# A change to a kernel

A Trainium2 kernel in raw Bass. Each change is traced through the code before it is run; then its result is given, and at the end why.

## The inputs

From the reference program:

~~~python
D_MODEL = 2048
BATCH = 1
SEQ = 256
DEPTH = 1
DEC_BATCH = 8
DEC_SEQ = 4
PAST_LEN = 2048
PAGE_SIZE = 128
HG_HEADS = 16
HG_KDIM = 128
HG_VDIM = D_MODEL // HG_HEADS
HG_CHUNK = 64
ML_HEADS = 8
ML_VDIM = D_MODEL // ML_HEADS
ML_QKDIM = ML_VDIM // 2
ML_CHUNK = 64
D_FF = ((8 * D_MODEL // 3 + 255) // 256) * 256
CONV_W = 3
EPS = 1e-6
HG_KW = HG_HEADS * HG_KDIM
HG_VW = HG_HEADS * HG_VDIM
ML_QKW = ML_HEADS * ML_QKDIM
ML_VW = ML_HEADS * ML_VDIM
IN_SPLITS = (HG_KW, HG_KW, HG_VW, HG_VW, ML_QKW, ML_QKW, ML_VW, ML_HEADS, ML_HEADS, ML_VW, D_MODEL, D_MODEL)
D_IN = sum(IN_SPLITS)
kernel_name = 'hgrn2_mlstm_convffn_adaln_step'
_drawn_inputs = setup_inputs
def setup_inputs(seed: int = 0) -> dict:
    key = jax.random.key(seed)
    ks = jax.random.split(key, 24)
    nrm = lambda k, shape, s: jax.random.normal(k, shape, jnp.float32) * s
    D = D_MODEL
    return {
        'x_prompt': nrm(ks[0], (BATCH, SEQ, D), 1.0),
        'x_sample': nrm(ks[1], (DEC_BATCH, DEC_SEQ, D), 1.0),
        'c_prompt': nrm(ks[2], (BATCH, D), 1.0),
        'c_sample': nrm(ks[3], (DEC_BATCH, D), 1.0),
        'state_hgrn': nrm(ks[4], (DEPTH, DEC_BATCH, HG_HEADS, HG_KDIM, HG_VDIM), 0.5),
        'state_mlstm_C': nrm(ks[5], (DEPTH, DEC_BATCH, ML_HEADS, ML_QKDIM, ML_VDIM), 0.5),
        'state_mlstm_n': nrm(ks[6], (DEPTH, DEC_BATCH, ML_HEADS, ML_QKDIM), 0.5),
        'state_mlstm_m': nrm(ks[7], (DEPTH, DEC_BATCH, ML_HEADS), 1.0),
        'state_conv': nrm(ks[8], (DEPTH, DEC_BATCH, CONV_W - 1, D_FF), 1.0),
        'ada_w': nrm(ks[9], (DEPTH, D, 6 * D), 0.5 * D ** -0.5),
        'ada_b': nrm(ks[10], (DEPTH, 6 * D), 0.02),
        'w_in': nrm(ks[11], (DEPTH, D, D_IN), D ** -0.5),
        'hg_lb_logits': nrm(ks[12], (DEPTH + 1, HG_KW), 0.1),
        'hg_norm_w': 1.0 + nrm(ks[13], (DEPTH, HG_VW), 0.02),
        'ml_i_bias': nrm(ks[14], (DEPTH, ML_HEADS), 0.1),
        'ml_f_bias': jnp.linspace(3.0, 6.0, ML_HEADS, dtype=jnp.float32)[None, :] + nrm(ks[15], (DEPTH, ML_HEADS), 0.1),
        'ml_norm_w': 1.0 + nrm(ks[16], (DEPTH, ML_VW), 0.02),
        'w_out': nrm(ks[17], (DEPTH, D, D), D ** -0.5),
        'conv_w': nrm(ks[18], (DEPTH, CONV_W, D_FF), CONV_W ** -0.5),
        'conv_b': nrm(ks[19], (DEPTH, D_FF), 0.02),
        'w_up': nrm(ks[20], (DEPTH, D, 2 * D_FF), D ** -0.5),
        'w_down': nrm(ks[21], (DEPTH, D_FF, D), D_FF ** -0.5),
        'final_norm_w': 1.0 + nrm(ks[22], (D,), 0.02),
    }
def setup_inputs(seed=0):
    import zlib
    import numpy as np
    out = dict(_drawn_inputs(seed))
    spreads = {}
    factors = {'hg_norm_w': 8.0, 'ml_norm_w': 8.0, 'conv_b': 8.0, 'final_norm_w': 2.829}
    for name, (base, spread) in spreads.items():
        noise = np.random.default_rng([zlib.crc32(name.encode()), seed]).standard_normal(out[name].shape)
        drawn = base * np.exp(spread * noise) if base else spread * noise
        out[name] = __import__('jax').numpy.asarray(drawn.astype(out[name].dtype))
    for name, factor in factors.items():
        out[name] = (out[name] * factor).astype(out[name].dtype)
    return out
~~~

## The kernel

This version passes the check below. Parts that the changes do not touch are left out, as marked.

~~~python
from contextlib import ExitStack
import numpy as np
import concourse.bass as bass
from concourse import mybir
F32 = mybir.dt.float32
F32R = mybir.dt.float32r
I32 = mybir.dt.int32
ALU = mybir.AluOpType
ACT = mybir.ActivationFunctionType
P = 128
D = 2048
KT = D // P
TP = 256
NS = 8
LS = 4
TS = NS * LS
T = TP + TS
TPAD = 3 * P
NB = 1 + NS
EPS = 1e-6
HH = 16
MH = 8
MV = 256
FF = 5632
FT = FF // P
CW = 3
SUB = 32
NSUB = TP // SUB
HSC = float(P) ** -0.5
NEG = -1.0e30
TINY = 1.0e-38
ROW_WK = 16
ROW_T = ROW_WK
CONST_ALL = 37
SEL_DONE = 11
X_FREE = 2
FREE = 1
LEAD = 3
RING = 4
KC = 4
CN = 256
C_HQ, C_HF, C_HI, C_HG = 0, 2048, 4096, 6144
C_MQ, C_MK, C_MV, C_MI, C_MF, C_MO = 8192, 9216, 10240, 12288, 12296, 12304
C_GA, C_GB = 14352, 16400
HG_KINDS = "sssa" * 12 + "ssss"
ML_KINDS = "sssa" + "sssassa" * 5 + "ssa" + "ss"
UP_KINDS = "sssasssasssasssassss"
THEN = "sss"
N_ADA1 = (0, 0, 0)
def ahead(base, i, chunks, pairs, split):
    return base[0] + i * chunks, base[1] + i * pairs, base[2] + i * split
def ada1_base(i):
    return ahead(N_ADA1, i, 8, 1, 0)
N_HG = (64, 8, 0)
def hg_base(i):
    return ahead(N_HG, i, len(HG_KINDS), 5, 40)
N_ML = hg_base(4)
def ml_base(i):
    return ahead(N_ML, i, len(ML_KINDS), 4, 32)
N_P1 = ml_base(4)
N_P2 = ahead(N_P1, 1, 24, 4, 24)
N_UP = ahead(N_P2, 1, 8, 4, 8)
def up2_base(i):
    return ahead(N_UP, i, len(UP_KINDS), 2, 16)
N_UP1 = up2_base(8)
def up1_base(i):
    return ahead(N_UP1, i, 8, 1, 8)
N_DOWN = up1_base(6)
def down_base(i):
    return ahead(N_DOWN, i, 44, 2, 44)
A_HG = 16
A_ML = A_HG + 4 * 3
A_UP = A_ML + 4 * 3
def before(kinds, k, kind):
    return kinds[:k].count(kind)
HG_DUE = {"tok": 1, "pt": 1, "state": 3, "ss": 6, "y": 6, "snew": 7, "out": 8}
HG_DUE_PE = {"tr": 0, "u": 2, "o": 5, "yT": 7}
ML_DUE = {"lr": 0, "mk": 2, "arg": 2, "dx": 4, "pm": 5, "mv": 6, "ss": 9, "f": 9, "rt": 10, "y": 10, "hh": 12, "c1": 13, "c2": 15}
ML_DUE_PE = {"qk": 1, "vT": 5, "num": 7, "yT": 11, "c1": 13, "c2": 14}
OUT_DUE = {"lr": 0, "mk": 2, "arg": 2, "dx": 3, "pm": 4, "mv": 5, "ss": 7, "f": 7, "rt": 8, "y": 8, "hh": 9, "c1": 10, "c2": 11}
OUT_DUE_PE = {"qk": 1, "vT": 4, "num": 6, "yT": 8, "c1": 10, "c2": 11}
HG_TURNS = (2, 11, 20, 29)
HG_TURNS_ML = (1, 8, 16, 23)
ML_TURNS = (0, 16)
OUT_TURNS = (0, 12)
def due_at(k, turns, due):
    return [(j, o) for j, first in enumerate(turns) for o in due if first + due[o] == k]
def in_order(turns, due):
    return sorted((first + due[o], j, list(due).index(o), o) for j, first in enumerate(turns) for o in due)
def build(nc, x_prompt, x_sample, c_prompt, c_sample, state_hgrn, state_mlstm_C, state_mlstm_n, state_mlstm_m,
          state_conv, ada_w, ada_b, w_in, hg_lb_logits, hg_norm_w, ml_i_bias, ml_f_bias, ml_norm_w, w_out,
          conv_w, conv_b, w_up, w_down, final_norm_w,
          y_prompt, y_sample, hg_p, hg_s, C_p, C_s, n_p, n_s, m_p, m_s, cv_p, cv_s):
    xT_spill = nc.dram_tensor("xT_spill", (P, KT * T), F32).ap()
    x1_spill = nc.dram_tensor("x1_spill", (P, KT * T), F32).ap()
    with ExitStack() as ctx:
        def sb(name, shape, dt=F32, stack=ctx):
            return stack.enter_context(nc.sbuf_tensor(name, shape, dt))
        def sem(name):
            return ctx.enter_context(nc.semaphore(name))
        raw = sb("raw", [P, RING, KC, CN])
        whi = sb("whi", [P, RING, KC, CN], F32R)
        wlo = sb("wlo", [P, RING, KC, CN], F32R)
        split = ExitStack()
        xh = sb("xh", [P, KT, T], F32R, stack=split)
        xl = sb("xl", [P, KT, T], F32R, stack=split)
        split.close()
        dno = sb("dno", [P, 4, T])
        sqd = sb("sqd", [P, 2, T])
        sqf = sb("sqf", [P, 2, T])
        sb("spare", [P, 8, T])
        x1f = sb("x1f", [P, KT, T])
        cs = sb("cs", [P, KT, 32])
        arows0 = sb("arows0", [P, CN])
        sel = sb("sel", [P, NB])
        mod = sb("mod", [P, 6 * KT, NB])
        par = sb("par", [P, 4, P])
        cst = sb("cst", [P, FT, NS * 2])
        ident = sb("ident", [P, P])
# ... lines 120 to 144 left out
        LR = sb("LR", [MH, 2 * T + TS + NS], stack=mixer)
        nnew = sb("nnew", [P, NB, MH], stack=mixer)
        ntok = sb("ntok", [NB * MH, P], stack=mixer)
        LRW = 2 * T + TS + NS
        EM = T + TS + NS
# ... lines 150 to 162 left out
        SQ = sb("SQ", [P, 3, 4, TPAD], stack=hg_mem)
        SG = sb("SG", [P, 2, 4, T], stack=hg_mem)
        WQ = sb("WQ", [P, 3, 4, TPAD], stack=hg_mem)
        WG = sb("WG", [P, 4, T], stack=hg_mem)
        X = sb("X", [P, 4, TPAD], stack=hg_mem)
        X2 = SG[:].rearrange("p a b t -> p (a b t)")[:, 0:4 * TPAD].rearrange("p (j t) -> p j t", t=TPAD)
        FR = sb("FR", [P, 4, 4, NSUB], stack=hg_mem)
        AC = sb("AC", [P, 4, 4, NSUB], stack=hg_mem)
        mid8 = sb("mid8", [P, 4, NSUB], stack=hg_mem)
        PT = sb("PT", [P, 3, P], stack=hg_mem)
        Vt = sb("Vt", [P, 3, P], stack=hg_mem)
        Kt = sb("Kt", [P, 3, P], stack=hg_mem)
        VM = sb("VM", [P, 2, P], stack=hg_mem)
        KH = sb("KH", [P, TPAD], stack=hg_mem)
        qs = sb("qs", [P, TP], stack=hg_mem)
        Qz = sb("Qz", [P, 4, 16], stack=hg_mem)
        Y = sb("Y", [P, 3, P], stack=hg_mem)
# ... lines 180 to 219 left out
        AB = 2 + TP + NS * (2 + LS)
# ... lines 221 to 227 left out
        last = ExitStack()
        yT = sb("yT", [P, KT, T], stack=last)
        ytm = sb("ytm", [P, 3, D], stack=last)
        last.close()
        ps = ctx.enter_context(nc.psum_tensor("ps", [P, 2, 2, 512], F32))
        R = ctx.enter_context(nc.psum_tensor("R", [P, 3, 512], F32))
        ab = ctx.enter_context(nc.psum_tensor("ab", [P, 512], F32))
# ... lines 235 to 255 left out
        hg = {n: sem("hg_" + n) for n in ("pad", "zero", "fs", "lf", "b", "bm", "exp", "qk", "fr", "cp", "vc", "ac", "sig", "gate",
                                          "kh", "vt", "sc", "kt", "tok", "pt", "vm", "u", "state", "s0", "o", "us", "ss", "rs",
                                          "scaled", "y", "yt", "snew", "out", "st")}
        ml = {n: sem("ml_" + n) for n in ("pad", "zero", "cp", "vc", "sig", "gate", "lr", "bc", "kT", "qk", "mk", "es", "arg",
                                          "dx", "pm", "qi", "vT", "mv", "vm", "c0", "n0", "num", "dn", "ss", "f", "rs", "cs", "y",
                                          "yt", "stp", "hh", "out", "st1", "c1", "cn", "st2", "c2", "st")}
        row_p = sem("row_p")
# ... lines 263 to 275 left out
        def known(eng, x):
            if not isinstance(x, int):
                eng.compute_val(x)
            return x
        def mid(a, n):
            return a.rearrange("p (a m) -> p a m", a=1).to_broadcast([a.shape[0], n, a.shape[1]])
        def rep_last(a, n):
            return a.rearrange("p (m a) -> p m a", a=1).to_broadcast([a.shape[0], a.shape[1], n])
        def rep3(a, n):
            return a.rearrange("p k (m a) -> p k m a", a=1).to_broadcast([a.shape[0], a.shape[1], a.shape[2], n])
        def seq(a, n):
            return a.rearrange("p (c t) -> p c t", t=n)
        def seq3(a, n):
            return a.rearrange("p k (c t) -> p k c t", t=n)
        def tok8(a):
            return a.rearrange("p (j e) -> p j e", e=32)[:, :, 0:2 * LS]
        def tok24(a):
            return a.rearrange("p (j r t) -> p j r t", r=8, t=LS)[:, :, 0:2, :]
        def by8(a):
            return a.rearrange("p (j e) -> p j e", e=2 * LS)
        def by24(a):
            return a.rearrange("p (j r t) -> p j r t", r=2, t=LS)
        def u_of(c):
            b = c % 4 % 3
            s = c // 4 + 2 * (c % 4 // 3)
            return R[:, b, P * s:P * (s + 1)]
        def hg_cols(i):
            return [c + 512 * i + 256 * u for c in (C_HQ, C_HF, C_HI, C_HG, C_GA) for u in range(2)]
        def ml_cols(i):
            return [C_MQ + 256 * i, C_MK + 256 * i] + [c + 512 * i + 256 * u for c in (C_MV, C_MO, C_GB) for u in range(2)]
# ... lines 306 to 310 left out
            def slot_free(N, k, kinds, tail):
                if k >= RING:
                    old, split = kinds[k - RING], before(kinds, k - RING + 1, "s")
                else:
                    old, split = tail[k], -tail[k + 1:].count("s")
                if old == "s":
                    sp.wait_ge(lo_done, N[2] + split)
                else:
                    sp.wait_ge(used, N[0] + k - RING + 1 + FREE)
            def load(k, view, kt, col):
                sp.dma_start(raw[:, k % RING], view[:, kt:kt + KC, bass.ds(col, CN)]).then_inc(landed[k % RING], 16)
            def stage(N, kinds, tail, view, cols, a0=None, length=4, kt0=0):
                for k, kind in enumerate(kinds):
                    slot_free(N, k, kinds, tail)
                    if kind == "s":
                        q = before(kinds, k, "s")
                        load(k, view, kt0 + KC * (q % length), cols[q // length])
                    else:
                        e = before(kinds, k, "a")
                        load(k, ada_v, KC * (e % 4), CN * (a0 + e // 4))
            def ada1_stage(i, first=False):
                for k in range(8):
                    if not first or k >= RING:
                        sp.wait_ge(used, ada1_base(i)[0] + k - RING + 1 + FREE)
                    load(k, ada_v, KC * (k % 4), 512 * i + CN * (k // 4))
            def hg_stage(i, tail):
                stage(hg_base(i), HG_KINDS, tail, win_v, hg_cols(i), A_HG + 3 * i)
            def ml_stage(i, tail):
                stage(ml_base(i), ML_KINDS, tail, win_v, ml_cols(i), A_ML + 3 * i)
            def down_stage(i):
                stage(down_base(i), "s" * 44, "ssss", down_v, [1024 * i + CN * u for u in range(4)], length=11)
# ... lines 342 to 370 left out
            sp.wait_ge(spill_1, 16)
        @block.tensor
        def _(pe):
            mm = nc.tensor.matmul
            def tr(out, in_):
                return nc.tensor.transpose(out, in_, ident[0:in_.shape[0], 0:in_.shape[0]])
            def nothing():
                return iter(())
            def drain(steps):
                for _ in steps:
                    pass
            def chunk(c, k, first, last, bank, hi, lo, kt0, steps, half=None):
                pe.wait_ge(lo_done, c)
                s = k % RING
                for kk in range(KC):
                    if half is not None and kk % 2 == 0:
                        pe.wait_ge(xlo, half + kk // 2)
                    for m in range(2):
                        cols = slice(P * m, P * (m + 1))
                        o = ps[:, bank, m, 0:T]
                        mm(o, whi[:, s, kk, cols], hi[:, kt0 + kk, :], start=first and kk == 0, stop=False)
                        mm(o, whi[:, s, kk, cols], lo[:, kt0 + kk, :], start=False, stop=False)
                        x = mm(o, wlo[:, s, kk, cols], hi[:, kt0 + kk, :], start=False, stop=last and kk == KC - 1)
                        if kk == KC - 1 and m == 1:
                            x.then_inc(used, 1)
                    next(steps, None)
            def ada_chunk(c, k, first, last, acc, kt0):
                s = k % RING
                pe.wait_ge(landed[s], 4 * c + 16 * (k // RING + 1))
                for kk in range(KC):
                    x = mm(acc[32 * kk:32 * kk + 32, 0:CN], cs[:, kt0 + kk, :], raw[:, s, kk, :], start=first, stop=last)
                x.then_inc(used, 1)
            def ada_turn(n, half, acc):
                pe.wait_ge(ada_rows, n + 1)
                for m in range(2):
                    x = mm(acc[:, CN + NB * m:CN + NB * (m + 1)], arows[half][:, P * m:P * (m + 1)], sel[:, :], start=True, stop=True)
                x.then_inc(ada_cols, 1)
            now = [0]
            def turns(order, step, head, i):
                for k, j, _, o in order:
                    while now[0] < k:
                        yield
                    yield from step(j, o, head + j, i)
            def stream(N, kinds, a0=None, steps=None, length=4, kt0=0, xparts=None, halves=None):
                steps = nothing() if steps is None else steps
                for k, kind in enumerate(kinds):
                    if kind == "s":
                        q = before(kinds, k, "s")
                        now[0] = q
                        b, s = q // length, q % length
                        if s == 0:
                            pe.wait_ge(bank_free[b % 2], N[1] + b // 2 + FREE)
                        if xparts is not None and b == 0:
                            pe.wait_ge(xlo, xparts + s + 1)
                        chunk(N[2] + q + 1, k, s == 0, s == length - 1, b % 2, xh, xl, kt0 + KC * s, steps, halves if q == 0 else None)
                    else:
                        e = before(kinds, k, "a")
                        if e % 4 == 0:
                            pe.wait_ge(ada_free, a0 - A_HG + e // 4 + FREE)
                        ada_chunk(N[0], k, e % 4 == 0, e % 4 == 3, ab, KC * (e % 4))
                    if k >= 2 and kinds[k - 2] == "a" and before(kinds, k - 1, "a") % 4 == 0:
                        ada_turn(a0 + before(kinds, k - 1, "a") // 4 - 1, 0, ab)
                drain(steps)
            def ada1_stream(i, hook=None):
                for k in range(8):
                    b, s = k // 4, k % 4
                    if s == 0:
                        pe.wait_ge(bank_free[b], ada1_base(i)[1] + FREE)
                    ada_chunk(ada1_base(i)[0], k, s == 0, s == 3, ps[:, b, 0, :], KC * s)
                    if s == 1 and b:
                        ada_turn(2 * i, 0, ps[:, 0, 0, :])
                    if hook is not None:
                        hook(k)
                ada_turn(2 * i + 1, 1, ps[:, 1, 0, :])
            pe.sem_inc(used, FREE)
            pe.wait_ge(const, 4)
            pe.wait_ge(ld_c, 32)
            pe.wait_ge(c_silu, 1)
            for kt in range(KT):
                x = tr(ab[:, NB * kt:NB * (kt + 1)], ctm[0:NB, P * kt:P * (kt + 1)])
            x.then_inc(c_t, 1)
            pe.wait_ge(ld_par, 16 * 9)
            for t, r in enumerate((128, 92, 88, 108)):
                x = tr(R[:, 2, P * t:P * t + r], partm[0:r, t, :])
            x.then_inc(par_t, 1)
            pe.wait_ge(const, SEL_DONE)
            pe.wait_ge(c_c, 1)
            pe.wait_ge(ld_x, 48)
            for i in range(4):
                def hook(k, i=i):
                    if k % 2:
                        kt = 4 * i + k // 2
                        pe.wait_ge(x_c, kt + X_FREE - 1)
                        for tt in range(3):
                            w = P if tt < 2 else TS
                            x = tr(R[:, k // 2 % 2, P * tt:P * tt + w], xtm[0:w, tt, P * kt:P * (kt + 1)])
                        x.then_inc(x_t, 1)
                ada1_stream(i, hook)
            pe.wait_ge(ld_conv, 16)
            for g in range(2):
                if g == 0:
                    pe.wait_ge(par_c, 1)
                    pe.wait_ge(c_c, 1)
                for ft in range(22 * g, 22 * g + 22):
                    x = tr((R[:, 2, :] if g == 0 else ab)[:, 16 * (ft - 22 * g):16 * (ft - 22 * g) + 16], cvr[:, P * ft:P * (ft + 1)])
                x.then_inc(cv_t, 1)
            pe.wait_ge(x_c, KT + X_FREE)
            pe.wait_ge(x_sum, KT)
            mm(R[:, 0, 0:T], ones[:, :], lnms[:, :], start=True, stop=True).then_inc(ms_done, 1)
            with pe.Fori(4, 8) as i:
                ada1_stream(i)
            pe.wait_ge(gw_lo, 1)
            pe.wait_ge(rs_done, 2)
            for g in range(2):
                for kt in range(KT):
                    pe.wait_ge(xlo, kt // KC + 1)
                    cols = slice(MH * g, MH * (g + 1))
                    o = R[0:MH, g, 0:T]
                    mm(o, gwh[:, kt, cols], xh[:, kt, :], start=kt == 0, stop=False)
                    mm(o, gwh[:, kt, cols], xl[:, kt, :], start=False, stop=False)
                    x = mm(o, gwl[:, kt, cols], xh[:, kt, :], start=False, stop=kt == KT - 1)
            x.then_inc(gmm, 1)
            def hg_step(j, o, n, i):
                q, k, v = WQ[:, 0, j, :], WQ[:, 1, j, :], WQ[:, 2, j, :]
                if o == "tr":
                    pe.wait_ge(hg["vc"], i + 1)
                    pe.wait_ge(hg["snew"], n + FREE)
                    for t in range(3):
                        x = tr(R[:, 1, P * t:P * (t + 1)], v[:, P * t:P * (t + 1)])
                    x.then_inc(hg["vt"], 1)
                    yield
                    pe.wait_ge(hg["cp"], 2 * (i + 1))
                    for t in range(3):
                        x = mm(R[:, 0, P * t:P * (t + 1)], k[:, P * t:P * (t + 1)], q[:, P * t:P * (t + 1)], start=True, stop=True)
                        if t == 2:
                            x.then_inc(hg["sc"], 1)
                        if t:
                            yield
                    pe.wait_ge(hg["kh"], 4 * (n + 1))
                    pe.wait_ge(hg["out"], n + FREE)
                    for t in range(3):
                        x = tr(R[:, 2, P * t:P * (t + 1)], KH[:, P * t:P * (t + 1)])
                    x.then_inc(hg["kt"], 1)
                    yield
                if o == "u":
                    pe.wait_ge(hg["tok"], 2 * (n + 1))
                    pe.wait_ge(hg["pt"], n + 1)
                    for c in (0, 1, 2, 4, 5, 6, 3, 7):
                        r = slice(SUB * (c % 4), SUB * (c % 4 + 1))
                        if c == 3:
                            pe.wait_ge(hg["u"], 3 * n + 2)
                        x = mm(u_of(c), Kt[r, c // 4, :], Vt[r, c // 4, :], start=True, stop=True)
                        if c in (2, 6, 7):
                            x.then_inc(hg["u"], 1)
                            yield
                if o == "o":
                    pe.wait_ge(hg["state"], 8 * (n + 1))
                    for t in range(2):
                        mm(R[:, 2, P * t:P * (t + 1)], PT[:, t, :], Vt[:, t, :], start=t == 0, stop=False, skip_group_check=True)
                    yield
                    mm(R[:, 2, TP:TPAD], PT[:, 2, :], Vt[:, 2, :], start=False, stop=False, skip_group_check=True)
                    for c in range(1, NSUB):
                        r = slice(SUB * (c % 4), SUB * (c % 4 + 1))
                        mm(R[r, 2, P * (c // 4):P * (c // 4 + 1)], qs[:, SUB * c:SUB * (c + 1)], Sst[:, c - 1, :], start=False, stop=False, skip_group_check=True)
                        if c == 3:
                            yield
                    yield
                    pe.wait_ge(hg["s0"], 16 * (n + 1))
                    for r in range(2):
                        for g in range(4):
                            x = mm(R[32 * g:32 * g + 2 * LS, 2, TP:TPAD], Qz[:, g, LS * r:LS * r + 2 * LS], S0[:, 2 * g + r, :], start=False, stop=r == 1, skip_group_check=True)
                    x.then_inc(hg["o"], 1)
                    yield
                    pe.wait_ge(hg["vm"], n + 1)
                    for g in range(4):
                        r = slice(32 * g, 32 * g + 32)
                        if g == 2:
                            pe.wait_ge(hg["us"], 2 * n + 1)
                        x = mm(R[:, g % 2, TP * (g // 2):TP * (g // 2 + 1)], Kt[r, 2, :], VM[r, :, :].rearrange("p a b -> p (a b)"), start=True, stop=True)
                        if g % 2:
                            x.then_inc(hg["us"], 1)
                            yield
                if o == "yT":
                    pe.wait_ge(hg["y"], n + 1)
                    for t in range(3):
                        x = tr(R[:, 2, P * t:P * (t + 1)], Y[:, t, :])
                    x.then_inc(hg["yt"], 1)
                    yield
            def ml_step(j, o, n, i):
                q, k = mWQ[:, j, :], mWQ[:, 2 + j, :]
                if o == "qk":
                    pe.wait_ge(ml["lr"], n + 1)
                    pe.wait_ge(ml["c2"], n + FREE)
                    mm(R[:, 0, 0:EM], ones8[:, :], mLR[:, :], start=True, stop=True).then_inc(ml["bc"], 1)
                    yield
                    pe.wait_ge(ml["cp"], 2 * (i + 1))
                    for t in range(3):
                        x = tr(R[:, 1, P * t:P * (t + 1)], k[:, P * t:P * (t + 1)])
                    x.then_inc(ml["kT"], 1)
                    yield
                    mm(R[:, 2, 0:TP], k[:, 0:P], q[:, 0:TP], start=True, stop=True)
                    yield
                    mm(R[:, 2, TP:TPAD], k[:, P:TP], q[:, P:TP], start=True, stop=True)
                    mm(R[:, 2, TPAD:4 * P], k[:, TP:TPAD], q[:, TP:TPAD], start=True, stop=True).then_inc(ml["qk"], 1)
                    yield
                if o == "vT":
                    pe.wait_ge(ml["vc"], i + 1)
# ... lines 578 to 580 left out
                    for t in range(3):
                        for v in range(2):
                            x = tr(R[:, t // 2, MV * (t % 2) + P * v:MV * (t % 2) + P * (v + 1)], mWQ[:, 4 + 2 * j + v, P * t:P * (t + 1)])
                        if t == 2:
                            x.then_inc(ml["vT"], 1)
                        if t:
                            yield
                if o == "num":
                    pe.wait_ge(ml["mv"], 2 * (n + 1))
                    pe.wait_ge(ml["pm"], n + 1)
                    pe.wait_ge(ml["qi"], n + 1)
                    mm(R[:, 0, 0:MV + 1], pm[:, 0:P], mV[:, 0, :], start=True, stop=True)
                    yield
                    mm(R[:, 1, 0:MV + 1], pm[:, P:TP], mV[:, 0, :], start=True, stop=False)
                    yield
                    mm(R[:, 1, 0:MV + 1], pm[:, TP:TPAD], mV[:, 1, :], start=False, stop=True)
                    yield
                    mm(R[:, 2, 0:MV + 1], pm[:, TPAD:4 * P], mV[:, 2, :], start=True, stop=False, skip_group_check=True)
                    yield
                    pe.wait_ge(ml["c0"], 16 * (n + 1))
                    pe.wait_ge(ml["n0"], n + 1)
                    for r in range(2):
                        for g in range(4):
                            x = mm(R[32 * g:32 * g + 2 * LS, 2, 0:MV + 1], mQz[:, g, LS * r:LS * r + 2 * LS], C0[:, 2 * g + r, :], start=False, stop=r == 1, skip_group_check=True)
                        if r:
                            x.then_inc(ml["num"], 1)
                        yield
                if o == "yT":
                    pe.wait_ge(ml["y"], n + 1)
                    for v in range(2):
                        for t in range(3):
                            x = tr(R[:, v, P * t:P * (t + 1)], mY[:, t, P * v:P * (v + 1)])
                        x.then_inc(ml["yt"], 1)
                        yield
                    for t in range(2):
                        mm(R[:, 2, 0:MV + 1], mK[:, t, :], mV[:, t, :], start=t == 0, stop=t == 1)
                        yield
                    mm(R[:, 2, MV + NS:MV + 2 * NS], mK[:, 2, :], bmask[:, :, :].rearrange("p a b -> p (a b)"), start=True, stop=True).then_inc(ml["stp"], 1)
                    yield
                if o == "c1":
                    pe.wait_ge(ml["hh"], 4 * (n + 1))
# ... lines 622 to 625 left out
                    x.then_inc(ml["st1"], 1)
                    yield
                if o == "c2":
                    pe.wait_ge(ml["c1"], n + 1)
# ... lines 630 to 632 left out
                    x.then_inc(ml["st2"], 1)
                    yield
            pe.wait_ge(cv_c, 2)
            stream(hg_base(0), HG_KINDS, A_HG)
# ... lines 637 to 639 left out
            for g, r in enumerate((8, 13, 14)):
                for t in range(2):
                    tr(R[:, 0, 32 * g + MH * t:32 * g + MH * (t + 1)], merged[0:MH, r, P * t:P * (t + 1)])
                x = tr(R[:, 0, 32 * g + 2 * MH:32 * g + 3 * MH], rowpad[:, P * g:P * (g + 1)])
            x.then_inc(row_t, 1)
            pe.wait_ge(row_c, 3)
            with pe.Fori(0, 3) as i:
                stream(hg_base(i + 1), HG_KINDS, A_HG + 3 + 3 * i, turns(in_order(HG_TURNS, HG_DUE_PE), hg_step, 4 * i, i))
            stream(ml_base(0), ML_KINDS, A_ML, turns(in_order(HG_TURNS_ML, HG_DUE_PE), hg_step, 12, 3))
            pe.wait_ge(hg["out"], HH + FREE)
            with pe.Fori(0, 3) as i:
# ... lines 651 to 666 left out
            def down(i, g0=None):
                for u in range(4):
                    pe.wait_ge(bank_free[u % 2], down_base(i)[1] + u // 2 + FREE)
                    for s in range(11):
# ... lines 671 to 674 left out
                        if i == 0 and k % 2 == 0 and k < 22:
# ... lines 676 to 679 left out
                            for t in range(4):
                                x = tr(R[0:2 + NS * 2, 1 + g % 2, P * t:P * (t + 1)], tails[:, 4 * g + t, :])
                            x.then_inc(tl_t, 1)
            down(0)
# ... lines 684 to 688 left out
            for tt in range(3):
                w = P if tt < 2 else TS
                for g in range(4):
# ... lines 692 to 698 left out
                    for t in range(4):
                        x = tr(R[0:w, e % 3, P * t:P * (t + 1)], yT[:, 4 * g + t, P * tt:P * tt + w])
                    x.then_inc(y_t, 1)
        @block.scalar
        def _(act):
            A = nc.scalar.activation
            def hi(N, k):
                s = k % RING
                act.wait_ge(landed[s], 4 * N[0] + 16 * (k // RING + 1))
                act.wait_ge(used, N[0] + k - 3 + FREE)
                A(whi[:, s], raw[:, s], ACT.Copy).then_inc(hi_done, 1)
            def ada_rows_of(half, acc):
                A(arows[half][:, :], acc[:, 0:CN], ACT.Copy).then_inc(ada_rows, 1)
# ... lines 712 to 717 left out
            def row128(a):
                return a.rearrange("(r c) -> r c", c=P)
# ... lines 720 to 743 left out
            def root(nth, src, scale):
                act.wait_ge(ms_done, nth)
                if nth > 1:
                    act.wait_ge(xn_done, 4 * (nth - 1))
                A(lnms[:, :], src, ACT.Ln, bias=epsc[:, 0:1], scale=scale).then_inc(rs_done, 1)
                act.wait_ge(rs_done, 2 * nth - 1)
                A(rstd[:, :], lnms[:, :], ACT.Exp, scale=-0.5).then_inc(rs_done, 1)
            def modulate(nth, tmp, shift, scale):
                act.wait_ge(sc_one, nth)
                for g in range(4):
                    act.wait_ge(xn_done, 4 * (nth - 1) + g + 1)
                    for kt in range(4 * g, 4 * g + 4):
                        x = A(tmp[:, kt, 0:TP], tmp[:, kt, 0:TP], ACT.Identity, bias=mod[:, shift + kt, 0:1], scale=mod[:, scale + kt, 0:1])
                    x.then_inc(md_p, 1)
                    act.wait_ge(md_p, 4 * (nth - 1) + g + 1)
                    act.wait_ge(md_s, 2 * (4 * (nth - 1) + g + 1))
                    if g == 0 and nth == 2:
                        act.wait_ge(used, N_UP[0] + FREE)
                    A(xh[:, 4 * g:4 * g + 4, :], tmp[:, 4 * g:4 * g + 4, :], ACT.Copy).then_inc(xhi, 1)
            def ada1(i, with_x):
                for k in range(8):
                    if k % 4 == 3:
                        act.wait_ge(used, ada1_base(i)[0] + k + 1 + FREE)
                        ada_rows_of(k // 4, ps[:, k // 4, 0, :])
                    if with_x and k % 2:
                        j = k // 2
                        act.wait_ge(x_t, 4 * i + j + 1)
                        A(xT[:, bass.ds(4 * i + j, 1), :].rearrange("p a b -> p (a b)"), R[:, j % 2, 0:T], ACT.Copy).then_inc(x_c, 1)
                if with_x:
                    act.wait_ge(x_c, 4 * (i + 1) + X_FREE)
                    A(merged[:, bass.ds(4 * i, 4), :], xT[:, bass.ds(4 * i, 4), :], ACT.Square).then_inc(sq_done, 1)
# ... lines 775 to 805 left out
            def stream(N, kinds, evict=None, hook=None, each=None):
                for k, kind in enumerate(kinds):
                    if (kinds + THEN)[k + LEAD] == "s":
                        hi(N, k + LEAD)
                    n = before(kinds, k, kind)
                    if kind == "s" and hook is not None:
                        hook(n)
                    if n % 4 == 3 and (kind == "a" or evict is not None):
                        act.wait_ge(used, N[0] + k + 1 + FREE)
                        if kind == "s":
                            evict(n // 4, n // 4 % 2)
                        else:
                            ada_rows_of(0, ab)
                    if kind == "s" and each is not None:
                        each(k, n)
            def to_padded(dst, b):
                A(dst[:, :, 0:TP], ps[:, b, :, 0:TP], ACT.Copy)
                A(dst[:, :, TP:TPAD].rearrange("p m (j e) -> p m j e", e=32)[:, :, :, 0:2 * LS],
                  ps[:, b, :, TP:T].rearrange("p m (j e) -> p m j e", e=2 * LS), ACT.Copy).then_inc(bank_free[b], 1)
# ... lines 825 to 861 left out
            def hg_prologue(q, i):
                if q == 0:
                    for p in range(2):
                        act.wait_ge(bank_free[p], hg_base(i + 1)[1] + FREE)
                    act.wait_ge(hg["qk"], 5 * (i + 1))
                    act.wait_ge(hg["out"], 4 * i + FREE)
                    for a in range(2):
                        A(WQ[:, a], SQ[:, a], ACT.Copy).then_inc(hg["cp"], 1)
                if q == 1:
                    A(SG[:, 0], SG[:, 0], ACT.Silu).then_inc(hg["sig"], 1)
                    A(SG[:, 1], SG[:, 1], ACT.Sigmoid).then_inc(hg["sig"], 1)
            def hg_step(j, o, n, i):
                if o == "tok":
                    act.wait_ge(hg["vt"], n + 1)
                    A(Vt[:, :, :].rearrange("p a b -> p (a b)"), R[:, 1, 0:TPAD], ACT.Copy).then_inc(hg["tok"], 1)
                    act.wait_ge(hg["kt"], n + 1)
                    A(Kt[:, :, :].rearrange("p a b -> p (a b)"), R[:, 2, 0:TPAD], ACT.Copy).then_inc(hg["tok"], 1)
                if o == "ss":
                    act.wait_ge(hg["o"], n + 1)
                    for t in range(3):
                        A(sqj[:, t, :], R[:, 2, P * t:P * (t + 1)], ACT.Square, scale=HSC, accum_out=ss3[:, t:t + 1]).then_inc(hg["ss"], 1)
                    act.wait_ge(hg["ss"], 3 * (n + 1))
                    A(rs3[:, :], ss3[:, :], ACT.Sqrt, bias=epsc[:, 0:1]).then_inc(hg["rs"], 1)
            def ml_evict(i, first=False):
# ... lines 886 to 901 left out
            def ml_prologue(q, i):
                if q == 0:
                    for p in range(2):
                        act.wait_ge(bank_free[p], ml_base(i + 1)[1] + FREE)
                    act.wait_ge(ml["out"], 2 * i + FREE)
                    A(mWQ[:, 0:2, :], mSQ[:, 0:2, :], ACT.Copy, scale=HSC).then_inc(ml["cp"], 1)
                    A(mWQ[:, 2:4, :], mSQ[:, 2:4, :], ACT.Copy).then_inc(ml["cp"], 1)
                if q == 1:
                    A(mSG[:, :, :], mSG[:, :, :], ACT.Sigmoid).then_inc(ml["sig"], 1)
            def ml_step(j, o, n, i):
# ... lines 912 to 924 left out
                if o == "mv":
                    act.wait_ge(ml["vT"], n + 1)
                    A(mV[:, 0:2, 0:MV], R[:, 0, :].rearrange("p (a b) -> p a b", a=2), ACT.Copy).then_inc(ml["mv"], 1)
                    A(mV[:, 2, 0:MV], R[:, 1, 0:MV], ACT.Copy).then_inc(ml["mv"], 1)
                if o == "ss":
                    act.wait_ge(ml["num"], n + 1)
                    A(mdn[:, :].rearrange("p (a b) -> p a b", b=1), R[:, 0:3, MV:MV + 1], ACT.Abs).then_inc(ml["dn"], 1)
                    for t in range(3):
                        A(msqj[:, t, :], R[:, t, 0:MV], ACT.Square, scale=float(MV) ** -0.5, accum_out=mss[:, t:t + 1]).then_inc(ml["ss"], 1)
                if o == "rt":
                    act.wait_ge(ml["f"], 3 * (n + 1))
# ... lines 936 to 940 left out
            with act.Fori(0, 3) as i:
                def hook(q):
                    hg_prologue(q, i)
                    for j, o in due_at(q, HG_TURNS, HG_DUE):
                        hg_step(j, o, 4 * i + j, i)
                    hg_front(q, i + 1)
                stream(hg_base(i + 1), HG_KINDS, hg_evict(i + 1), hook)
            def hook(q):
                hg_prologue(q, 3)
                for j, o in due_at(q, HG_TURNS_ML, HG_DUE):
                    hg_step(j, o, 12 + j, 3)
            stream(ml_base(0), ML_KINDS, ml_evict(None, True), hook)
            act.wait_ge(hg["out"], HH + FREE)
            with act.Fori(0, 3) as i:
                def hook(q):
                    ml_prologue(q, i)
                    for j, o in due_at(q, ML_TURNS, ML_DUE):
                        ml_step(j, o, 2 * i + j, i)
# ... lines 959 to 963 left out
            def hook(k):
                ml_prologue(k, 3)
                for j, o in due_at(k, OUT_TURNS, OUT_DUE):
                    ml_step(j, o, 6 + j, 3)
# ... lines 968 to 973 left out
            def squares(k, n):
                if n % 2:
                    act.wait_ge(x1_a, n + 1)
                    A(mixo[:, 2 * n - 2:2 * n + 2, :], xT2[:, 2 * n - 2:2 * n + 2, :], ACT.Square).then_inc(x1_sq, 1)
# ... lines 978 to 1027 left out
        def _(dve):
            TT, TSC, STT = nc.vector.tensor_tensor, nc.vector.tensor_scalar, nc.vector.scalar_tensor_tensor
            def lo(N, k, kinds):
                s = k % RING
                dve.wait_ge(hi_done, N[2] + before(kinds, k + 1, "s"))
                TT(wlo[:, s], raw[:, s], whi[:, s].bitcast(F32), ALU.subtract).then_inc(lo_done, 1)
            for s in (bank_free[0], bank_free[1], ada_free, hg["snew"], hg["out"], ml["c2"], ff_conv, ff_lo):
                dve.sem_inc(s, FREE)
            nc.vector.memset(cs[:, :, :], 0.0).then_inc(c_zero, 1)
# ... lines 1037 to 1042 left out
            def ada_block(n, acc, freed):
                dve.wait_ge(ada_cols, n + 1)
                TT(mod[:, bass.ds(2 * n, 2), :], acc[:, CN:CN + 2 * NB].rearrange("p (m b) -> p m b", b=NB),
                   rep_last(bias_row[:, bass.ds(2 * n, 2)], NB), ALU.add).then_inc(freed, 1)
            def stream(N, kinds, a0=None, hook=None, each=None):
                for k, kind in enumerate(kinds):
                    if (kinds + THEN)[k + LEAD] == "s":
                        lo(N, k + LEAD, kinds + THEN)
                    if kind == "s" and hook is not None:
                        hook(before(kinds, k, "s"))
                    if k >= 2 and kinds[k - 2] == "a" and before(kinds, k - 1, "a") % 4 == 0:
                        ada_block(a0 + before(kinds, k - 1, "a") // 4 - 1, ab, ada_free)
                    if kind == "s" and each is not None:
                        each(k, before(kinds, k, "s"))
            def ada1_stream(i):
                for b in range(2):
                    ada_block(2 * i + b, ps[:, b, 0, :], bank_free[b])
# ... lines 1060 to 1085 left out
                def parts(g):
                    dve.wait_ge(xhi, (0 if nth == 1 else 9) + g + 1)
                    TT(xl[:, 4 * g:4 * g + 4, :], tmp[:, 4 * g:4 * g + 4, :], xh[:, 4 * g:4 * g + 4, :].bitcast(F32), ALU.subtract).then_inc(xlo, 1)
# ... lines 1089 to 1104 left out
            def row(ins):
                cnt[0] += 1
                ins.then_inc(row_d, 1)
                dve.wait_ge(row_d, cnt[0])
# ... lines 1109 to 1150 left out
            def hg_step(j, o, n, i):
                h = n
                if o == "pt":
                    count = known(dve, n + 1)
                    dve.wait_ge(const, CONST_ALL)
                    dve.wait_ge(hg["sc"], count)
                    nc.vector.copy_predicated(PT[:, :, :], hmask[:, :, :], R[:, 0, 0:TPAD].rearrange("p (a b) -> p a b", a=3)).then_inc(hg["pt"], 1)
                if o == "state":
                    dve.wait_ge(hg["u"], 3 * (n + 1))
                    dve.wait_ge(hg["ac"], i + 1)
                    dve.wait_ge(hg["st"], 32 * (n + 1))
                    nc.vector.tensor_copy(Sst[:, 0, :], u_of(0)).then_inc(hg["state"], 1)
                    for c in range(1, NSUB):
                        dve.wait_ge(hg["state"], 8 * n + c)
                        STT(Sst[:, c, :], Sst[:, c - 1, :], AC[:, 2, j, c:c + 1], u_of(c), ALU.mult, ALU.add).then_inc(hg["state"], 1)
                if o == "y":
                    dve.wait_ge(hg["rs"], 2 * n + 1)
                    nc.vector.reciprocal(rs3[:, :], rs3[:, :]).then_inc(hg["rs"], 1)
                    dve.wait_ge(hg["rs"], 2 * n + 2)
                    TT(Y[:, :, :], R[:, 2, 0:TPAD].rearrange("p (a b) -> p a b", a=3), rep_last(rs3[:, :], P), ALU.mult).then_inc(hg["y"], 1)
                if o == "snew":
                    dve.wait_ge(hg["us"], 2 * (n + 1))
                    dve.wait_ge(hg["scaled"], n + 1)
                    s = S0[:, :, :].rearrange("p (a b r) v -> p a b (r v)", b=2, r=2)
                    TT(s, s, R[:, 0:2, :].rearrange("p b (a v) -> p a b v", a=2), ALU.add).then_inc(hg["snew"], 1)
                if o == "out":
                    dve.wait_ge(hg["yt"], n + 1)
# ... lines 1178 to 1182 left out
            def ml_step(j, o, n, i):
# ... lines 1184 to 1196 left out
                if o == "f":
# ... lines 1198 to 1202 left out
                    dve.wait_ge(ml["f"], 3 * n + 2)
                    dve.wait_ge(ml["ss"], 3 * (n + 1))
                    STT(md2[:, :], mss[:, :], TINY, md2[:, :], ALU.max, ALU.add).then_inc(ml["f"], 1)
                if o == "y":
# ... lines 1207 to 1233 left out
            with dve.Fori(0, 3) as i:
                def hook(q):
                    for j, o in due_at(q, HG_TURNS, HG_DUE):
                        hg_step(j, o, 4 * i + j, i)
                    hg_front(q, i + 1)
                stream(hg_base(i + 1), HG_KINDS, A_HG + 3 + 3 * i, hook)
            def hook(k):
                for j, o in due_at(k, HG_TURNS_ML, HG_DUE):
                    hg_step(j, o, 12 + j, 3)
            stream(ml_base(0), ML_KINDS, A_ML, hook)
# ... lines 1244 to 1246 left out
                def hook(k):
                    for j, o in due_at(k, ML_TURNS, ML_DUE):
                        ml_step(j, o, 2 * i + j, i)
                stream(ml_base(i + 1), ML_KINDS, A_ML + 3 + 3 * i, hook)
            def parts(a, b, n):
                dve.wait_ge(xhi, n)
                TT(xl[:, a:b, :], merged[:, a:b, :], xh[:, a:b, :].bitcast(F32), ALU.subtract).then_inc(xlo, 1)
            for g in range(3):
                parts(4 * g, 4 * g + 4, 4 + g + 1)
            def gate(u):
                return mod[:, 2 * KT + 2 * u:2 * KT + 2 * u + 2, :]
            def first_part(k, n):
                if n % 3 == 2:
                    u = n // 3
                    if u == 0:
                        dve.wait_ge(ml["cp"], 2 * 4)
                        dve.wait_ge(ml["vc"], 4)
                        dve.wait_ge(ml["gate"], 4)
                        dve.wait_ge(ada_free, 8 + FREE)
                    b, kt = u % 2, slice(2 * u, 2 * u + 2)
                    dve.wait_ge(used, N_P1[0] + k + 1 + FREE)
                    TT(mixo[:, kt, 0:TP], ps[:, b, :, 0:TP], gate(u)[:, :, 0:1].to_broadcast([P, 2, TP]), ALU.mult).then_inc(x1_m, 1)
                    TT(seq3(mixo[:, kt, TP:T], LS), seq3(ps[:, b, :, TP:T], LS), rep3(gate(u)[:, :, 1:NB], LS), ALU.mult).then_inc(bank_free[b], 1)
            def hook(k):
                for j, o in due_at(k, OUT_TURNS, OUT_DUE):
                    ml_step(j, o, 6 + j, 3)
# ... lines 1273 to 1275 left out
            def second_part(k, u):
                b, kt = u % 2, slice(2 * u, 2 * u + 2)
                dve.wait_ge(used, N_P2[0] + k + 1 + FREE)
                dve.wait_ge(x1_m, u + 1)
                dve.wait_ge(bank_free[b], N_P1[1] + u // 2 + 1 + FREE)
                for m in range(2):
                    STT(mixo[:, 2 * u + m, 0:TP], ps[:, b, m, 0:TP], gate(u)[:, m, 0:1], mixo[:, 2 * u + m, 0:TP], ALU.mult, ALU.add).then_inc(x1_p, 1)
                TT(seq3(x1s[:, b], LS), seq3(ps[:, b, :, TP:T], LS), rep3(gate(u)[:, :, 1:NB], LS), ALU.mult).then_inc(bank_free[b], 1)
                dve.wait_ge(bank_free[b], N_P2[1] + u // 2 + 1 + FREE)
                TT(mixo[:, kt, TP:T], mixo[:, kt, TP:T], x1s[:, b], ALU.add).then_inc(x1_p, 1)
# ... lines 1286 to 1342 left out
            for kt in range(KT):
                STT(yT[:, kt, :], x1f[:, kt, :], par[:, 1, 32 + kt:33 + kt], rstd[:, :], ALU.mult, ALU.mult).then_inc(y_w, 1)
            for e in range(1, 12, 2):
                dve.wait_ge(y_t, e + 1)
# ... lines 1347 to 1350 left out
        def _(pool):
            G, SEL = nc.gpsimd.tensor_tensor, nc.gpsimd.affine_select
# ... lines 1353 to 1355 left out
            def cst_(ins):
                cnt[0] += 1
                ins.then_inc(const, 1)
                pool.wait_ge(const, cnt[0])
# ... lines 1360 to 1416 left out
            def ready(s, count):
                count = known(pool, count)
                pool.wait_ge(const, CONST_ALL)
                pool.wait_ge(s, count)
            def hg_front(g):
                ready(hg["exp"], 3 * (g + 1))
                nc.gpsimd.tensor_copy(FR[:, 1], seq3(X2[:, :, 0:TP], SUB)[:, :, :, SUB - 1]).then_inc(hg["fr"], 1)
                nc.gpsimd.tensor_copy(FR[:, 3].rearrange("p h (j r) -> p h j r", r=2),
                                      X2[:, :, TP:TPAD].rearrange("p h (j r t) -> p h j r t", r=8, t=LS)[:, :, :, 0:2, LS - 1]).then_inc(hg["fr"], 1)
                ready(hg["fr"], 3 * g + 2)
                G(FR[:, 2], FR[:, 0], FR[:, 1], ALU.mult).then_inc(hg["fr"], 1)
            def hg_prologue(i):
                ready(hg["cp"], 2 * (i + 1))
                ready(hg["out"], 4 * i + FREE)
                nc.gpsimd.tensor_copy(WQ[:, 2], SQ[:, 2]).then_inc(hg["vc"], 1)
                ready(hg["fr"], 3 * (i + 1))
                nc.gpsimd.tensor_copy(AC[:, :, :, :], FR[:, :, :, :]).then_inc(hg["ac"], 1)
                ready(hg["ac"], i + 1)
            def hg_gate(i):
                ready(hg["sig"], 2 * (i + 1))
                G(WG[:, :, :], SG[:, 0], SG[:, 1], ALU.mult).then_inc(hg["gate"], 1)
            def hg_keys(j):
                q, k = WQ[:, 0, j, :], WQ[:, 1, j, :]
                G(seq(KH[:, 0:TP], SUB), seq(k[:, 0:TP], SUB), rep_last(AC[:, 1, j, :], SUB), ALU.mult).then_inc(hg["kh"], 1)
                G(tok24(KH[:, TP:TPAD]), tok24(k[:, TP:TPAD]), rep3(AC[:, 3, j, :].rearrange("p (j r) -> p j r", r=2), LS), ALU.mult).then_inc(hg["kh"], 1)
                G(seq(qs[:, :], SUB), seq(q[:, 0:TP], SUB), rep_last(AC[:, 0, j, :], SUB), ALU.mult).then_inc(hg["kh"], 1)
                nc.gpsimd.tensor_copy(Qz[:, :, :].rearrange("p j (r e) -> p j r e", e=8)[:, :, :, 0:LS], tok24(q[:, TP:TPAD])).then_inc(hg["kh"], 1)
            def hg_load(n):
                ready(hg["st"], 32 * (n + 1))
                pool.dma_start(S0[:, :, :], state_hgrn[0].rearrange("b h k v -> h k b v")[bass.ds(n, 1)].rearrange("o k b v -> (o k) b v")).then_inc(hg["s0"], 16)
            def hg_heads(i, n0, front=None):
# ... lines 1448 to 1454 left out
                for j in range(4):
                    n = n0 + j
                    ready(hg["tok"], 2 * (n + 1))
                    G(VM[:, :, :], mid(Vt[:, 2, :], 2), rep_last(rmask[:, :], P), ALU.mult).then_inc(hg["vm"], 1)
                    if j == 2 and front is not None:
# ... lines 1460 to 1470 left out
            def ml_prologue(i):
                ready(ml["cp"], 2 * (i + 1))
                ready(ml["out"], 2 * i + FREE)
                nc.gpsimd.tensor_copy(mWQ[:, 4:8, :], mSQ[:, 4:8, :]).then_inc(ml["vc"], 1)
            def ml_gate(i):
                ready(ml["sig"], i + 1)
                G(mWG[:, :, :], mSG[:, 0:4, :], mSG[:, 4:8, :], ALU.mult).then_inc(ml["gate"], 1)
            def ml_load(n):
                ready(ml["st"], 32 * (n + 1))
                pool.dma_start(C0[:, :, 0:MV], state_mlstm_C[0].rearrange("b h k v -> h k b v")[bass.ds(n, 1)].rearrange("o k b v -> (o k) b v")).then_inc(ml["c0"], 16)
                nc.gpsimd.tensor_copy(C0[:, :, MV:MV + 1], n0v[:, :, bass.ds(n, 1)]).then_inc(ml["n0"], 1)
# ... lines 1482 to 1520 left out
            def x_back():
                pool.wait_ge(ml["out"], MH + FREE)
                pool.dma_start(xT2[:].rearrange("p a b -> p (a b)"), xT_spill).then_inc(back_x, 16)
# ... lines 1524 to 1573 left out
_INS = ['x_prompt', 'x_sample', 'c_prompt', 'c_sample', 'state_hgrn', 'state_mlstm_C', 'state_mlstm_n', 'state_mlstm_m',
        'state_conv', 'ada_w', 'ada_b', 'w_in', 'hg_lb_logits', 'hg_norm_w', 'ml_i_bias', 'ml_f_bias', 'ml_norm_w', 'w_out',
        'conv_w', 'conv_b', 'w_up', 'w_down', 'final_norm_w']
_OUTS = [(1, 256, 2048), (8, 4, 2048), (1, 1, 16, 128, 128), (1, 8, 16, 128, 128), (1, 1, 8, 128, 256), (1, 8, 8, 128, 256),
         (1, 1, 8, 128), (1, 8, 8, 128), (1, 1, 8), (1, 8, 8), (1, 1, 2, 5632), (1, 8, 2, 5632)]
def kernel(**inputs):
# ... lines 1580 to 1583 left out
    for name in _INS:
        a = np.ascontiguousarray(inputs[name])
        arrays[f"in_{name}"] = a
        args.append(nc.dram_tensor(f"in_{name}", a.shape, mybir.dt.from_np(a.dtype), kind="ExternalInput").ap())
    for i, shape in enumerate(_OUTS):
        args.append(nc.dram_tensor(f"out_{i}", shape, F32, kind="ExternalOutput").ap())
# ... lines 1590 to 1593 left out
~~~

## The check

Each version is built for the chip and then run in the instruction-level simulator with its race detector on. The run must end, and the outputs must be finite and agree with the reference within bounds. A version can fail by a data race, a semaphore race, a deadlock, NaN or inf, wrong values, a read of memory that it has not written, or a refusal by the build. The simulator fills memory that was never written with NaN and refuses most reads of bytes that still belong to an earlier tile.

## Change 1, to the kernel above

~~~diff
--- before.py
+++ after.py
@@ -410,7 +410,8 @@
                 for k, j, _, o in order:
                     while now[0] < k:
                         yield
-                    yield from step(j, o, head + j, i)
+                    drain(step(j, o, head + j, i))
+                    yield
             def stream(N, kinds, a0=None, steps=None, length=4, kt0=0, xparts=None, halves=None):
                 steps = nothing() if steps is None else steps
                 for k, kind in enumerate(kinds):
~~~

### Trace

1. The diff has one hunk, in the tensor engine's `turns`. `yield from step(j, o, head + j, i)` becomes `drain(step(...))` followed by one `yield`. Every matmul, transpose and wait of a step is now emitted in a single `next(steps, None)`, where each sub-step used to take its own. Touched: the placement of all `hg_step` and `ml_step` work (PSUM `R`, the `hg[...]` and `ml[...]` semaphores) relative to the chunk matmuls on `ps` and their `used` increments. No shape, count or target changes.

2. Where do the sub-steps fall inside a chunk? `chunk` calls `next(steps, None)` after each of four `kk`. `used` is incremented at `kk == KC - 1 and m == 1`, before the fourth `next`. Work placed in the first three `next` calls of a chunk therefore comes before that chunk's `used` in PE order, and work in the fourth comes after it. A step now lies wholly in one slot, so its late waits can move ahead of one or more `used` increments.

3. What do the partner engines need to reach hook q, at list index k? ACT first runs `hi(N, k + LEAD)`, which waits `act.wait_ge(used, N[0] + k - 3 + FREE)` with k+3 in place of k. That means chunks 0..k-1 are complete. DVE first runs `lo(N, k + LEAD, ...)`, waiting on the matching `hi_done`. So a PE wait placed before the end of chunk q is met by an event of hook q or earlier, but not by one of hook q+1 when `kinds[k+3]` is "s".

4. Is `HG_TURNS = (2, 11, 20, 29)` safe in the Fori loop?
   - `tr` for j=1 is due at 11 and waits `hg["snew"]` (hook 2+7=9) and `hg["out"]` (hook 2+8=10). Both come earlier.
   - `u` at 4 waits on `tok` and `pt` from hook 3.
   - `o` at 7 waits on `state` from hook 5. Its `us` wait of 2n+1 is met by PE itself at g=1.
   - `yT` at 9 waits on `y` from hook 8.
   - The last turn starts at 29 with `out` at 37, below the 40 split chunks.

   The `kh`, `vm` and `s0` producers sit in `hg_heads`, partly left out. Nothing printed stalls this loop.

5. Is `HG_TURNS_ML = (1, 8, 16, 23)` safe, in the first ML stream with heads 12..15? Head 12 has `yT` at 1+7=8 and its `out` at hook 1+8=9. Head 13 has `tr` at 8. `in_order` sorts by (k, j), so chunk q=8 gets `yT` of head 12, then `tr` of head 13. Here `out` comes one hook later than `tr`.

6. Before the change, chunk q=8 held `yT` (kk=0), the `vt` part (kk=1), and the two `sc` parts (kk=2, 3). The part with `pe.wait_ge(hg["out"], n + FREE)` fell at kk=0 of q=9, after chunk 8's `used`. After the change, kk=0 holds `yT` and kk=1 holds all of `tr`, including `hg["out"] >= 13 + 1 = 14`, with kk=2 and kk=3 of chunk 8 still unissued.

7. What is `hg["out"]` at that point? It starts at FREE=1. `pe.wait_ge(hg["out"], HH + FREE)` after all heads fits one increment per head, so heads 0..11 give 13. The fourteenth belongs to head 12's `out` step, which DVE emits at hook 9. The increment line itself is in left-out lines of `hg_step`, but the step begins with the visible `dve.wait_ge(hg["yt"], n + 1)` and ACT's printed `hg_step` has no `out` branch.

8. Can DVE reach hook 9? `ML_KINDS` starts sssa sssassa sssassa. The q values are 0,1,2 at k=0..2; 3,4,5 at 4..6; 6,7 at 8,9; 8 at k=11; 9 at k=12. At k=12, `kinds[15]` is "s" (k=14 is the "a"), so `lo(N, 15, ...)` precedes the hook. It waits `hi_done >= N[2] + 12`. ACT's `hi(N, 15)` waits `used >= N[0] + 12 + FREE`, so chunk k=11 must be complete. PE is inside k=11 with `used` at N[0]+11+FREE.

9. Does another wait block PE before this one? `snew` for head 13 needs head 12's `snew`, at hook 8 (k=11). There `kinds[14]` is "a", so no `lo` intervenes, and `us` was issued earlier. PE gets through to the `out` wait.

10. The cycle closes: PE waits on `hg["out"]` from DVE, DVE on `hi_done` from ACT, ACT on `used` from PE. It is fixed by program order on three in-order queues, so it holds on every schedule. The waits guarding `R` are all kept, so no earlier race shows in the printed lines. The forecast is a deadlock in the first ML stream at head 13.

Verdict before the run: it deadlocks (chance of passing: 3 in 100).

### Result

The version deadlocked.

~~~text
DeadlockException: Deadlock detected!
simulate(): machine quiescent with 45 timeline(s) still parked — deadlock:
  core 0 I-12506: parked on SemWait { wait: SyncWait { sync_type: semaphore, id: 106, ant_name: Some("used"), wait_mode: sem_ge_imm, wait_value: Some(285), wait_reg: None }, receive_overhead_ns: 8 }
  core 0 I-14698: parked on SemWait { wait: SyncWait { sync_type: semaphore, id: 104, ant_name: Some("hi_done"), wait_mode: sem_ge_imm, wait_value: Some(172), wait_reg: None }, receive_overhead_ns: 7 }
  core 0 I-16523: parked on SemWait { wait: SyncWait { sync_type: semaphore, id: 173, ant_name: Some("hg_tok"), wait_mode: sem_ge_imm, wait_value: Some(28), wait_reg: None }, receive_overhead_ns: 35 }
  core 0 I-5275: parked on SemWait { wait: SyncWait { sync_type: semaphore, id: 187, ant_name: Some("hg_out"), wait_mode: sem_ge_imm, wait_value: Some(14), wait_reg: None }, receive_overhead_ns: 29 }
[cut]
~~~

## Trying a fix

Steps 6 to 10 found it: I-5275 is PE awaiting hg_out 14, I-12506 ACT awaiting used 285, I-14698 DVE awaiting hi_done 172. The KH transpose needs its own step, due one chunk later. Wider turns would not fit: three gaps of 8 push the last out past chunk 31.

~~~diff
--- before.py
+++ after.py
@@ -75,5 +75,5 @@
     return kinds[:k].count(kind)
 HG_DUE = {"tok": 1, "pt": 1, "state": 3, "ss": 6, "y": 6, "snew": 7, "out": 8}
-HG_DUE_PE = {"tr": 0, "u": 2, "o": 5, "yT": 7}
+HG_DUE_PE = {"tr": 0, "kt": 1, "u": 2, "o": 5, "yT": 7}
 ML_DUE = {"lr": 0, "mk": 2, "arg": 2, "dx": 4, "pm": 5, "mv": 6, "ss": 9, "f": 9, "rt": 10, "y": 10, "hh": 12, "c1": 13, "c2": 15}
 ML_DUE_PE = {"qk": 1, "vT": 5, "num": 7, "yT": 11, "c1": 13, "c2": 14}
@@ -508,4 +508,5 @@
                         if t:
                             yield
+                if o == "kt":
                     pe.wait_ge(hg["kh"], 4 * (n + 1))
                     pe.wait_ge(hg["out"], n + FREE)
~~~

The out wait of head 13 now falls in chunk 9, after chunk 8's used increment, and DVE supplies it at hook 9; head 15 gets the same at 24. ACT's tok at hook first + 1 finds kt in that chunk, and u follows at + 2. Counts stay unchanged. The remaining risk is a wait inside o, num or c1 that draining moved ahead of a Pool event in left-out lines. Chance of passing: 86 in 100.

The patched version passed the check.

The pass confirms that moving the KH transpose one chunk later ends the deadlock, and that no left-out Pool wait blocks the drained steps; the patched version was not run on a chip. It cures the fault and adds no wait. It gives up part of the change: the work of `tr`, four slots before the change and one after it, now takes two, while other steps stay whole. Keeping `yield from` for `tr` alone is another place; it was not run.

## Why change 1 failed

A wait must not precede, in its own stream, an increment that its producer needs first. The rule comes from the code: the three queues run in order, and `used`, `hi_done` and `hg["out"]` tie them to each other. Before the change `yield from` kept it, by spreading `tr` over four slots. The Trainium skill's page on debugging hangs lists unsatisfiable semaphore waits as a cause, so a chip would hang too (not run).

The trace in hindsight. The forecast of a deadlock was right. Steps 6 to 8 decided it, and they hold. Step 8 left its values symbolic; with `N[0]` = 64 + 4·52 = 272 they become 285 awaited on `used`, with 284 reached, and 160 + 12 = 172 on `hi_done`. The message bears out the two awaited values. Step 3's condition is wrong as written: with k as the list index of hook q it gives `kinds[14]`, an "a", for q=8, yet hook 9 does need chunk 8. Its `kinds[k+3]` has to be read with k as the list index of hook q+1, as step 8 reads it.

Step 7 inferred the place of the `out` increment from left-out lines, on one increment per head; the wait for 14 and the pass of the patched version agree with that. Step 9 assumed that the `snew` wait for head 13 is met, although `scaled` has a left-out producer; the instruction parked on `hg_out` settles it. Step 4's view that the Fori loop does not stall is borne out by ACT having got as far as its wait for 285.

To carry over. When a generator's sub-steps are merged into one slot, take each late wait and check that its producer's hook does not first need the completion increment of the chunk that now encloses the wait, or of a later one. Do this for every turn table, since here only the tighter `HG_TURNS_ML` spacing is shown to deadlock.
